# A change to a kernel

A Trainium2 kernel in Tile. Each change is traced through the code before it is run; then its result is given, and at the end why.

## The inputs

From the reference program:

~~~python
D_MODEL = 1024
BATCH = 1
SEQ = 256
DEPTH = 2
GRID_W = 64
CTX_LEN = 256
EPS = 1e-6
D_MIX = D_MODEL
W_POOL = D_MIX // 4
W_CONV = D_MIX // 4
W_NA = D_MIX // 4
W_SSD = D_MIX - W_POOL - W_CONV - W_NA
POOL_WINDOWS = (2, 4, 8, 16)
POOL_GROUP = W_POOL // len(POOL_WINDOWS)
CONV_K = 3
NA_HEADS = 4
NA_HEAD_DIM = W_NA // NA_HEADS
WIN_R = 8
WIN_C = 16
COL_BLOCK = 16
COL_BAND = 32
SSD_HEAD_DIM = 64
SSD_HEADS = W_SSD // SSD_HEAD_DIM
SSD_GROUPS = 2
SSD_STATE = 128
SSD_CONV_K = 3
SSD_CHUNK = 128
SSD_XBC = W_SSD + 2 * SSD_GROUPS * SSD_STATE
D_IN_PROJ = W_POOL + 3 * W_CONV + 3 * W_NA + W_SSD + SSD_XBC + 2 * SSD_HEADS
PROJ_SPLITS = (W_POOL, W_POOL + 3 * W_CONV, W_POOL + 3 * W_CONV + 3 * W_NA)
D_FF = 2816
N_EXPERTS = 8
TOP_K = 2
D_FF_EXPERT = 1408
kernel_name = 'hybrid_pool_conv_na_ssd_moe_dit'
~~~

The reference program's inputs, by name, type and shape:

~~~text
x: float32 [1, 256, 1024]
c: float32 [1, 1024]
ctx: float32 [1, 256, 1024]
c_ctx: float32 [1024]
w_ada: float32 [2, 1024, 6144]
b_ada: float32 [2, 6144]
g_mix: float32 [2, 1024]
g_ffn: float32 [2, 1024]
w_in: float32 [2, 1024, 2824]
w_out: float32 [2, 1024, 1024]
pool_w: float32 [2, 4, 64, 64]
pool_scale: float32 [2, 256]
conv_w: float32 [2, 3, 256]
na_rpb: float32 [2, 4, 15, 31]
ssd_conv_w: float32 [2, 3, 768]
ssd_conv_b: float32 [2, 768]
ssd_dt_bias: float32 [2, 2, 4]
ssd_a_log: float32 [2, 2, 4]
ssd_d: float32 [2, 4]
ssd_norm_g: float32 [2, 256]
ffn_w_gu: float32 [1, 1024, 5632]
ffn_w_down: float32 [1, 2816, 1024]
moe_router: float32 [1, 1024, 8]
moe_w_gu: float32 [1, 8, 1024, 2816]
moe_w_down: float32 [1, 8, 1408, 1024]
g_final: float32 [1024]
~~~

## The kernel

This version passes the check below. Parts that the changes do not touch are left out, as marked.

~~~python
from contextlib import ExitStack, contextmanager
import numpy as np
import concourse.bass as bass
import concourse.tile as tile
from concourse import mybir
F32 = mybir.dt.float32
F32R = mybir.dt.float32r
I32 = mybir.dt.int32
AF = mybir.ActivationFunctionType
OP = mybir.AluOpType
AX = mybir.AxisListType
P = 128
T = 512
NEG = -1.0e30
EPS = 1e-6
NEXP = 8
TCARGS = dict(schedule_with_timeline_sim=True)
NRAW = 5
NRAWA = (0, 2)
NRAWF = 10
PSB = dict(g=4, s=2, m=2)
TMPB = dict(t2=6, sd=4, sh=4, at=4)
NEARLY = 264
NSPLIT = 3
DFF = 2816
DFE = 1408
KORD = (4, 5, 6, 7, 0, 1, 2, 3)
OSLOT = ("xst", "Bt", "nab", "zs", None, None, "BT", "CT")
ADAFILL = (0, 1, 0, 1, 0, 1, 0, 1, 0, 1, 0, 1, 0, 1, 0, 1, 0, 0, 1, 1, 0, 0, 0, 2, 0, 0, 0, 0, 0, 0, 0, 0, 0, 0, 0, 0, 0, 0, 0, 0, 1, 1, 1, 0, 0, 1, 0, 0, 0, 1, 0, 0, 0, 1, 0, 0, 0, 0, 0, 0, 0, 2)
NATT = ((4, 4, 4, 4, 4, 4, 4, 4, 4, 4, 4, 4, 4, 4, 4, 4), (2, 2, 2, 2, 2, 2, 2, 2, 2, 2, 2, 2, 2, 2, 2, 2))
ATAGS = 'mmm'
G4 = 'gggg'
# ... lines 33 to 45 stand in the diff
DPS = 'sm'
ADAPIN = ((1,), (0, 1), (0, 1))
TASKS = {1: (0, 4), 6: (1,), 7: (2,), 8: (3,)}
CUTS = (1, 2)
LATER = 6
AHEAD = 16
MCOL = dict(z0=1792, z1=1920, q0=1024, q1=1152, k0=1280, k1=1408, xs0=2048, xs1=2176, B0=2304, B1=2432, C0=2560, C1=2688,
            pool0=0, pool1=128, h0=256, h1=384, bg0=512, bg1=640, cg0=768, cg1=896)
MFIRST = ("xs0", "xs1", "B0", "B1")
MORDER = (('C0', 'C1', 'z0', 'z1', 'q0', 'q1', 'k0', 'k1', 'h0', 'pool1', 'pool0', 'cg0', 'bg0', 'h1', 'cg1', 'bg1'), ('C0', 'C1', 'z1', 'z0', 'q1', 'k0', 'q0', 'k1', 'pool1', 'pool0', 'h0', 'cg0', 'bg0', 'h1', 'cg1', 'bg1'))
CONST = {}
def _const_pack():
    cols = []
    pos = 0
    def add(name, a):
        nonlocal pos
        a = np.asarray(a, np.float32).reshape(P, -1)
        CONST[name] = (pos, a.shape[1])
        pos += a.shape[1]
        cols.append(a)
    i = np.arange(P)
    add("sel", (i[:, None] % 32 == np.arange(8)[None, :]))
    add("ones", np.ones((P, P)))
    add("ident", np.eye(P))
    add("up", (i[:, None] <= i[None, :]))
    add("low", (i[:, None] >= i[None, :]))
    add("ups", (i[:, None] < i[None, :]))
    add("iota", np.broadcast_to(i[None, :], (P, P)))
    add("iota8", np.broadcast_to(np.arange(8)[None, :], (P, 8)))
    t = np.arange(256)
    inv = np.zeros((P, 2, 256), np.float32)
    for g, win in enumerate((2, 4, 8, 16)):
        lo = np.clip(t - win // 2, 0, 256)
        hi = np.clip(t - win // 2 + win, 0, 256)
        inv[(g % 2) * 64:(g % 2) * 64 + 64, g // 2, :] = (np.float32(1.0) / (hi - lo).astype(np.float32))[None]
    add("inv", inv)
    add("negf", np.where(i[:, None] <= i[None, :], 0.0, NEG))
    add("negr", np.where(i[:, None] >= i[None, :], 0.0, NEG))
    return np.concatenate(cols, axis=1).astype(np.float32)
CONST_ARR = np.ascontiguousarray(_const_pack())
SH_F = [("cvec", 16), ("bada", 96), ("gmix", 16), ("gffn", 16), ("gfin", 8), ("router", 64)]
LY_F = [("poolw", 256), ("pscale", 2), ("convw", 6), ("sconvw", 18), ("sconvb", 6), ("dtb", 8), ("alog", 8),
        ("ssdd", 256), ("ssdg", 256)]
# ... lines 89 to 105 left out
def pack_inputs(inp):
# ... lines 107 to 110 left out
    xx = np.concatenate([g["x"][0], g["ctx"][0]], axis=0)
# ... lines 112 to 117 left out
    put(sh, SH, "cvec", np.stack([feat(g["c"][0]), feat(g["c_ctx"])], axis=2))
    put(sh, SH, "bada", np.concatenate([feat(g["b_ada"][l]) for l in range(2)], axis=1))
    put(sh, SH, "gmix", np.concatenate([feat(g["g_mix"][l]) for l in range(2)], axis=1))
    put(sh, SH, "gffn", np.concatenate([feat(g["g_ffn"][l]) for l in range(2)], axis=1))
# ... lines 122 to 125 left out
    for l in range(2):
# ... lines 127 to 132 left out
        put(ly[l], LY, "convw", np.stack([feat(g["conv_w"][l, i]) for i in range(3)], axis=2))
        put(ly[l], LY, "sconvw", np.stack([feat(g["ssd_conv_w"][l, i]) for i in range(3)], axis=2))
# ... lines 135 to 152 left out
    for nt, ch in enumerate(ADA):
# ... lines 154 to 157 left out
    for i, n in enumerate(MFIRST):
        first[:, :, :, :, i, :] = wi[:, :, :, MCOL[n]:MCOL[n] + P].reshape(2, 4, 2, P, P).transpose(0, 1, 3, 2, 4)
    out["wi0"] = first.reshape(2, 4, P, 1024)
    vd = np.concatenate([wi[..., 1536:1792], wi[..., 2816:2824]], axis=3)
    out["wi1"] = np.ascontiguousarray(vd.reshape(2, 2, 4, P, 264).transpose(0, 1, 3, 2, 4)).reshape(2, 2, P, 1056)
    rest = np.empty((2, 16, P, 8, P), np.float32)
    for l in range(2):
        for i, n in enumerate(MORDER[l]):
# ... lines 166 to 183 left out
    out["fd"] = np.ascontiguousarray(np.concatenate(blocks, axis=0)).reshape(22, P, 1024)
# ... lines 185 to 191 left out
class Piece:
    def __init__(self, col, n, expert, whole):
        self.col, self.row, self.n, self.expert, self.whole = col, col % P, n, expert, whole
class Kern:
    def __init__(self, tc, a, dbg=None, stop=None):
        self.tc, self.nc, self.a, self.dbg = tc, tc.nc, a, dbg
        nc = self.nc
        self.V, self.A, self.G, self.E = nc.vector, nc.scalar, nc.gpsimd, nc.tensor
# ... lines 200 to 202 left out
        self.rank, self.nsel, self.flushaft, self.adaaft, self.mgu = None, 0, None, None, None
        self.adatag, self.lead, self.alead = "s", None, None
    def weights(self, ap, n=1024):
        return self.split(self.raw(ap, n, split=True), n)
    def split(self, r, n=1024):
        wh = self.splitp.tile([P, 1056], F32R, name="wh")
        wl = self.splitp.tile([P, 1056], F32R, name="wl")
        cuts = CUTS[self.ahead is not None]
        cut = n // cuts
        for i in range(cuts):
            h, lo = (t[:, i * cut:i * cut + cut] for t in (wh, wl))
# ... lines 214 to 225 left out
        return wh, wl
    def raw(self, ap, n=1024, parts=1, pool=None, split=False):
# ... lines 228 to 250 left out
        r = pool.tile([P, 1056], F32, name="raw")
# ... lines 252 to 269 left out
    def mm(self, out, l, r, start=True, stop=True):
        return self.E.matmul(out, l, r, start=start, stop=stop, skip_group_check=True)
# ... lines 272 to 287 left out
        return self.psum.tile([P, 512], F32, tag=tag, name=name, bufs=PSB[tag])
# ... lines 289 to 292 left out
    def small(self, n, name="sm", dt=F32):
        return self.smp.tile([P, n], dt, tag="sm%d" % n, name=name)
    def rsqrt(self, ms, n):
        V = self.V
        ti = self.small(n, "rsi", I32)
# ... lines 298 to 300 left out
        V.tensor_scalar(ti, ms.bitcast(I32), 1, None, op0=OP.logical_shift_right)
        if n == 2:
            V.tensor_scalar(mh, ms, -0.5, None, op0=OP.mult)
        V.tensor_scalar(y.bitcast(I32), ti, -1.0, float(0x5F3759DF), op0=OP.mult, op1=OP.add)
        for _ in range(3):
# ... lines 306 to 314 left out
    def hilo(self, pair, sl, src):
        self.A.activation(pair[:, 0, sl], src, AF.Copy)
        return self.V.tensor_tensor(pair[:, 1, sl], src, pair[:, 0, sl].bitcast(F32), op=OP.subtract)
# ... lines 318 to 325 left out
        self.V.tensor_scalar(chv, cv, 0.5, None, op0=OP.mult)
# ... lines 327 to 351 left out
    def ada_end(self, l, group, ev):
        n = len(group)
        o = self.ps(self.adatag, "adao")
        for q in range(4):
            m = self.mm(o[:, 2 * n * q:2 * n * q + 2 * n], ev[:, q * P:q * P + P], self.cst("sel")[:, 0:2 * n])
# ... lines 357 to 359 left out
        for i, nt in enumerate(group):
            self.ada_out(l, nt, o[:, 0:8 * n].rearrange("p (q i j) -> p q i j", i=n, j=2)[:, :, i])
    def ada_out(self, l, nt, ov):
# ... lines 363 to 365 left out
        for q0 in (0, 2):
            c0 = ch[q0]
            o = self.V.tensor_tensor(m[:, q0:q0 + 2, :], ov[:, q0:q0 + 2, :],
# ... lines 369 to 408 left out
    def rbcast(self, r, nt, after=None):
# ... lines 410 to 430 left out
    def normed(self, l, c0, rb, name):
        H, first, last = [], [], []
        for k in range(8):
# ... lines 434 to 436 left out
            fs, ls = [], []
            sl = [slice(j * 256, j * 256 + 256) for j in range(2)]
            for j, s in enumerate(sl):
                fs.append(self.V.scalar_tensor_tensor(h[:, s], self.x[:, k, s], ga[:, j:j + 1], rb[:, s],
                                                      op0=OP.mult, op1=OP.mult))
                hi = self.A.activation(H[k][:, 0, s], h[:, s], AF.Identity, bias=sh[:, j:j + 1])
            for j, s in enumerate(sl):
                ls.append(self.V.scalar_tensor_tensor(H[k][:, 1, s], h[:, s], sh[:, j:j + 1],
                                                      H[k][:, 0, s].bitcast(F32), op0=OP.add, op1=OP.subtract))
            first.append(fs)
            last.append(ls)
            if k == 0:
                self.inorder(fs)
                self.lead, self.alead = fs[-1], hi
            else:
                self.inorder(last[k - 2][-1:] * (k > 1) + fs + last[k - 1])
            yield H
    def three(self, out, w, c0, X, sl, start, stop):
        wh, wl = w
        s = slice(c0, c0 + P)
        first = self.mm(out, wh[:, s], X[:, 0, sl], start=start, stop=False)
        self.mm(out, wl[:, s], X[:, 0, sl], start=False, stop=False)
        self.mm(out, wh[:, s], X[:, 1, sl], start=False, stop=stop)
        return first
    def group4(self, src, X, sls, korder=range(8), w0=None):
        pst = [self.ps(t, "g4") for t in G4]
        for b in range(4):
            w = self.weights(src[b]) if b or not w0 else w0
            for kk in range(2):
                k = 2 * b + kk
                for m in range(4):
                    sl = sls[m]
                    n = sl.stop - sl.start
                    self.three(pst[m][:, :n], w, (kk * 4 + m) * P, X[korder[k]], sl, k == 0, k == 7)
        return pst
    def tile1(self, src, X, sl):
        p = self.ps("g", "g1")
        w = self.weights(src)
        n = sl.stop - sl.start
        for k in range(8):
            self.three(p[:, :n], w, k * P, X[k], sl, k == 0, k == 7)
        return p
    def setup(self, es):
        tc, nc = self.tc, self.nc
        self.persist = es.enter_context(tc.tile_pool(name="persist", bufs=1))
        self.smp = es.enter_context(tc.tile_pool(name="small", bufs=4))
        self.psum = es.enter_context(tc.tile_pool(name="psum", bufs=4, space=bass.MemoryType.PSUM))
        self.accp = es.enter_context(tc.tile_pool(name="accp", bufs=1))
        self.adap = es.enter_context(tc.tile_pool(name="adap", bufs=1))
        self.rawp = es.enter_context(tc.tile_pool(name="rawp", bufs=NRAW))
        self.splitp = es.enter_context(tc.tile_pool(name="splitp", bufs=NSPLIT))
# ... lines 488 to 506 left out
        V = self.V
# ... lines 508 to 522 left out
    def evac_conv(self, name, ps, n):
# ... lines 524 to 531 left out
        else:
            y = self.cy.rearrange("p s t -> p (s t)")
            self.V.tensor_tensor(y, ps[:, :n * 256], y, op=OP.mult)
            self.hilo(self.out(2 + c), slice(0, n * 256), y)
    def evac_pool(self, name, ps, n):
        i = int(name[-1])
        V = self.V
# ... lines 539 to 558 left out
        for h in range(2):
            r = slice(64 * h, 64 * h + 64)
# ... lines 561 to 570 left out
    def vdt(self, l, H):
        pst = [self.ps(t, "vps") for t in VT]
        for b in range(2):
            wh, wl = self.weights(self.a["wi1"][l, b], 1056)
            for kk in range(4):
                k = 4 * b + kk
                s = slice(kk * 264, kk * 264 + 264)
                for t in range(4):
                    ts = slice(t * P, t * P + P)
                    p = pst[t][:, 0:264]
                    self.mm(p, H[k][:, 0, ts], wh[:, s], start=k == 0, stop=False)
                    self.mm(p, H[k][:, 0, ts], wl[:, s], start=False, stop=False)
                    self.mm(p, H[k][:, 1, ts], wh[:, s], start=False, stop=k == 7)
# ... lines 584 to 592 left out
        self.V.scalar_tensor_tensor(zh, th, 1.0, zh, op0=OP.add, op1=OP.mult)
# ... lines 594 to 599 left out
    def attn(self, full):
        V, A = self.V, self.A
        def scores(ctx, c, qt):
# ... lines 603 to 606 left out
            for i in range(2):
                r = slice(64 * i, 64 * i + 64)
# ... lines 609 to 612 left out
        def stage1(ctx, h, qt, S):
# ... lines 614 to 618 left out
            if ctx:
                V.tensor_reduce(nm, S[:, :nk], axis=AX.X, op=OP.max, negate=True)
                A.activation(pr, S[:, :nk], AF.Exp, bias=nm, accum_out=sm)
            else:
# ... lines 623 to 625 left out
                V.tensor_reduce(nm, sb, axis=AX.X, op=OP.max, negate=True)
# ... lines 627 to 643 left out
        live = []
# ... lines 645 to 652 left out
        def pv(ctx, c):
# ... lines 654 to 664 left out
            self.hilo(self.out(4 + c), slice(o0, o0 + 256), op[:, :256])
# ... lines 666 to 685 left out
    def ssd(self, full):
        V, A, G = self.V, self.A, self.G
# ... lines 688 to 695 left out
        V.tensor_tensor(ab, ab, x, op=OP.max)
# ... lines 697 to 701 left out
        V.tensor_scalar(s, u, 2.0, None, op0=OP.add)
        V.reciprocal(s, s)
        V.tensor_tensor(s, s, u, op=OP.mult)
        q = sm(32, "dtq")
        V.tensor_tensor(q, s, s, op=OP.mult)
# ... lines 707 to 710 left out
        V.scalar_tensor_tensor(pl, pl, 1.0, s, op0=OP.add, op1=OP.mult)
        V.tensor_scalar(x, x, 0.0, None, op0=OP.max)
        dt = sm(32, "dt")
        V.scalar_tensor_tensor(dt, pl, 2.0, x, op0=OP.mult, op1=OP.add)
# ... lines 715 to 731 left out
        V.tensor_tensor(cs, cs, dt, op=OP.mult)
# ... lines 733 to 739 left out
        self.hilo(la2, slice(0, 32), la)
# ... lines 741 to 743 left out
        st = {}
# ... lines 745 to 781 left out
        def decay(c, d):
# ... lines 783 to 786 left out
            for h in range(4):
                s = slice(h * P, h * P + P)
# ... lines 789 to 792 left out
            for h in range(4):
                s = slice(h * P, h * P + P)
# ... lines 795 to 797 left out
        for c in (2, 3, 0, 1) if full else (0, 1):
            ts = slice(c * P, c * P + P)
# ... lines 800 to 805 left out
            gp = self.ps("s", "gram")
            for g in range(2):
                self.mm(gp[:, g * P:g * P + P], self.BT[:, g, ts], self.CT[:, g, ts])
            gm = self.tmp("gram", "sh")[:, :256]
            A.copy(gm, gp[:, :256])
# ... lines 811 to 829 left out
            for d in ds:
                for h in range(4):
                    s = slice(h * 64, h * 64 + 64)
# ... lines 833 to 843 left out
        for f in range(2):
# ... lines 845 to 847 left out
            self.hilo(self.out(6 + f), slice(0, nt * P), p[:, :nt * P])
    def mixer_first(self, l, acc, pre=None, fill=None):
        al = slice(0, T)
# ... lines 851 to 875 left out
    def slot(self, tag, n=None):
# ... lines 877 to 884 left out
    def mixer(self, l, full, first, fill):
# ... lines 886 to 888 left out
        V, A = self.V, self.A
        n = 2 if full else 1
        self.slots, self.O, self.n = {}, {}, n
# ... lines 892 to 900 left out
        al, la = slice(0, T), slice(0, 256 * n)
        for i, name in enumerate(MFIRST):
            self.evac_xbc(name, pst[i], 2)
        self.vdt(l, H)
        units, todo, ssd, attn = iter(()), set(MORDER[l]), True, True
        for i, name in enumerate(MORDER[l]):
# ... lines 907 to 919 left out
            todo.discard(name)
            if ssd and not todo & {"C0", "C1", "z0", "z1"}:
                ssd = self.ssd(full)
            if attn and not todo & {"q0", "q1", "k0", "k1"}:
                attn, units = None, self.attn(full)
            for _ in range(NATT[l][i]):
                next(units, None)
            fill()
        for _ in units:
# ... lines 929 to 947 left out
    def resid(self, l, c0, d, ps, n, acc=None):
        gt = self.modt[l, c0 + d]
        for j in range(n):
            s = slice(j * 256, j * 256 + 256)
            self.V.scalar_tensor_tensor(self.x[:, d, s], ps[:, s], gt[:, j:j + 1], self.x[:, d, s],
# ... lines 953 to 955 left out
    def ffn(self, l, acc, fill):
        self.adatag = FADA
        V, A = self.V, self.A
# ... lines 959 to 963 left out
        al = slice(0, T)
# ... lines 965 to 976 left out
        for gi, n in enumerate(FGROUPS):
# ... lines 978 to 1009 left out
    def route_chunk(self, k):
# ... lines 1011 to 1013 left out
        if k % 4 == 0:
            self.htr = [self.ps("sg"[k // 4], "httr") for _ in range(2)]
# ... lines 1016 to 1024 left out
    def moe_route(self, fill):
        V, A, E = self.V, self.A, self.E
        mp = self.moep
        self.ht = mp.tile([P, 2, 2, 1024], F32R, name="ht", bufs=1)
# ... lines 1029 to 1031 left out
        for n, shape, tag, bufs in late:
# ... lines 1033 to 1037 left out
        ones, ups = (mp.tile([P, P], F32R, name="r" + c, bufs=1) for c in ("ones", "ups"))
# ... lines 1039 to 1043 left out
        def s16(name):
            t = mp.tile([P, 16], F32, name=name, bufs=1)
            return t, t.rearrange("p (t e) -> p t e", t=2)
        def s64(name):
            t = mp.tile([P, 128], F32, tag="sorting", name=name, bufs=1)
            return t[:, 0:64].rearrange("p (i e) -> p i e", i=8), t.rearrange("p (t i e) -> p t i e", t=2, i=8)
        def s8(name):
            return mp.tile([P, 8], F32, name=name, bufs=1)
# ... lines 1052 to 1059 left out
        for j in range(2):
            mxv = mp.tile([P, 2], F32, name="topv%d" % j, bufs=1)
            turn.append(V.tensor_reduce(mxv, Lv, axis=AX.X, op=OP.max))
# ... lines 1063 to 1065 left out
            ix = mp.tile([P, 2], F32, name="topi%d" % j, bufs=1)
            turn.append(V.tensor_reduce(ix, eqv, axis=AX.X, op=OP.min))
# ... lines 1068 to 1073 left out
        mk = mp.tile([P, 16], F32R, name="emask", bufs=1)
        turn.append(V.tensor_tensor(mk, masks[0][0], masks[1][0], op=OP.add))
        self.flushaft = turn[-1]
        rp = self.ps("m", "rank")
# ... lines 1078 to 1094 left out
        q, _ = s64("longer")
        turn.append(V.tensor_tensor(q, key[:, None, :].to_broadcast([P, 8, 8]),
                                    key[:, :, None].to_broadcast([P, 8, 8]), op=OP.is_gt))
        sel, ops = self.select(0, rk)
        turn.append(ops.pop(0))
        pos = s8("lpos")
        turn.append(V.tensor_reduce(pos, q, axis=AX.X, op=OP.add))
        turn.append(ops.pop(0))
        oh = mp.tile([P, 64], F32, name="order", bufs=1)
# ... lines 1104 to 1106 left out
        def by_order(src, name):
            _, q = s64(name)
# ... lines 1109 to 1111 left out
            return x, xv, [a, V.tensor_reduce(xv, q, axis=AX.X, op=OP.add)]
        self.rank, rsv, ops = by_order(rkv, "ranks")
        turn += ops
        turn += self.select(0, self.rank, sel, 1)[1]
        for hh, t in LOORD[0]:
            parts(hh, t)
        q, _ = s64("oheid")
        turn.append(V.tensor_tensor(q, ohv, io8[:, None, :].to_broadcast([P, 8, 8]), op=OP.mult))
        eid = s8("eid")
        turn.append(V.tensor_reduce(eid, q, axis=AX.X, op=OP.add))
        eidi = mp.tile([P, 8], I32, name="eidi", bufs=1)
        turn.append(V.tensor_copy(eidi, eid))
        for hh, t in LOORD[1]:
            parts(hh, t)
        self.xslots = self.xslots + [self.early]
        self.eid = {0: 0}
        for i in range(1, 8):
            self.eid[i] = self.nc.values_load(eidi[0:1, i:i + 1], engines=[mybir.EngineType.SP], min_val=1, max_val=7)
        self.inorder(turn)
        sel = self.select_flat(0, sel)
        self.parts = {0: self.pieces(0)}
        self.moe_gather(self.parts[0], sel, True)
        self.ada_flush()
        e2 = mp.tile([P, 2], F32, name="ge2", bufs=1)
        V.tensor_tensor(e2, vals[1], vals[0], op=OP.subtract)
        A.activation(e2, e2, AF.Exp)
        g1 = mp.tile([P, 2], F32, name="gg1", bufs=1)
        V.tensor_scalar(g1, e2, 1.0, None, op0=OP.add)
        V.reciprocal(g1, g1)
        V.tensor_tensor(e2, e2, g1, op=OP.mult)
        gate, gv = s16("gate")
        t1, t1v = s16("gtmp")
        V.tensor_tensor(gv, masks[0][1], g1[:, :, None].to_broadcast([P, 2, 8]), op=OP.mult)
        V.tensor_tensor(t1v, masks[1][1], e2[:, :, None].to_broadcast([P, 2, 8]), op=OP.mult)
        V.tensor_tensor(gate, gate, t1, op=OP.add)
        self.gate, gsv, _ = by_order(gv, "gates")
        self.back = {0: self.moe_back(0, sel, 1)}
        self.dump("d_gate", gate)
        self.dump("d_rank", rk)
        cnt = s8("lcnt")
        V.tensor_copy(cnt, rp[:, 0:8])
        yield
        cap = s8("slots")
        for i in range(8):
            if i == 0 or CAPS[i] != CAPS[i - 1]:
                self.G.memset(cap[:, i:8], float(CAPS[i]))
        ov = s8("over")
        q, _ = s64("lens")
        self.inorder([self.glu, V.tensor_tensor(q, ohv, cnt[:, None, :].to_broadcast([P, 8, 8]), op=OP.mult)])
        V.tensor_reduce(ov, q, axis=AX.X, op=OP.add)
# ... lines 1162 to 1172 stand in the diff
            V.tensor_reduce(at, ky, axis=AX.X, op=OP.min)
            V.tensor_scalar(at, at, 64.0, None, op0=OP.add)
            oj = self.small(8, "ovo")
            V.tensor_scalar(oj, io8, at, None, op0=OP.is_equal)
            V.tensor_tensor(oj, oj, ov, op=OP.mult)
            V.tensor_tensor(ov, ov, oj, op=OP.subtract)
            ky = self.small(8, "ove")
            V.tensor_tensor(ky, eid, oj, op=OP.mult)
            V.tensor_reduce(nv[:, j:j + 1], ky, axis=AX.X, op=OP.add)
            for src, dst in ((restv, self.orank), (gsv, self.ogate)):
                pk = self.small(16, "ovp")
# ... lines 1184 to 1190 stand in the diff
        return src[:, t * 8 + i:t * 8 + i + 1]
    def select(self, g, rank, sel=None, n0=0):
        n = len(GROUPS[g])
        first = sel is None
        if first:
            self.nsel += 1
            if self.nsel % 2:
                sel = self.accp.tile([P, 2, 2, P], F32R, tag="acc", name="sel")
            else:
# ... lines 1200 to 1212 stand in the diff
        return sel, ops
    def select_flat(self, g, sel):
        return [sel[:, t, :len(GROUPS[g])].rearrange("p e s -> p (e s)") for t in range(2)]
    def one_hot(self, out, place, skip=0):
        return self.V.tensor_scalar(out, self.cst("iota")[:, :out.shape[-1]], float(skip + 1), place, op0=OP.add,
                                    op1=OP.is_equal)
    def select_back(self, sel, gates):
        n = len(gates)
        selT = self.moep.tile([P, 2, 256], F32R, name="selT", bufs=2)
        gs = self.moep.tile([P, 2], F32, name="gslot", bufs=2)
        gp = self.ps("m", "gsps")
        p = self.ps("m", "seltr")
# ... lines 1225 to 1234 stand in the diff
        return selT, gs
# ... lines 1236 to 1252 stand in the diff
        for ps in pieces:
            if ps[0].whole:
                t = self.moep.tile([P, 1, 8, P], F32, name="xgw" if last else "xgv", bufs=1)
            for c in ps:
                if not c.whole:
                    c.x = self.moep.tile([P, 2, 8, P], F32R, tag="xg", name="xg", bufs=2)[:, :, :, :c.n]
                else:
                    c.x = t[:, :, :, c.row:c.row + c.n]
        m = None
        for kp in range(4):
            p = self.ps("s", "gath")
            for i in range(2):
                k = 2 * kp + i
                for j, (q, t) in enumerate((q, t) for q in range(2) for t in range(2)):
                    prev, m = m, self.mm(p[:, i * n:i * n + n], self.ht[:, q, t, k * P:k * P + P], sel[t],
                                         start=j == 0, stop=j == 3)
                    if prev is not None:
                        self.inorder([prev, m])
                    elif self.mgu is not None:
                        self.inorder([self.mgu, m])
            pv = p[:, :2 * n].rearrange("p (k s) -> p k s", k=2)
            for c in sorted((c for ps in pieces for c in ps), key=lambda c: c.whole):
                src = pv[:, :, c.col:c.col + c.n]
                if c.whole:
                    sh = self.modt[1, 24 + 2 * kp, 2][:, :, 0:1].to_broadcast([P, 2, c.n])
                    self.V.tensor_tensor(c.x[:, 0, 2 * kp:2 * kp + 2], src, sh, op=OP.add)
                    continue
                for i in range(2):
                    k = 2 * kp + i
                    sh = self.modt[1, 24 + k][:, 0:1]
                    self.A.activation(c.x[:, 0, k], src[:, i], AF.Identity, bias=sh)
                    self.V.scalar_tensor_tensor(c.x[:, 1, k], src[:, i], sh, c.x[:, 0, k].bitcast(F32),
                                                op0=OP.add, op1=OP.subtract)
    def expert(self, eids, passes, ys, last=False):
        V, A, E = self.V, self.A, self.E
        mp, a = self.moep, self.a
        whole, split = set(), set()
        for pieces, _ in passes:
            if pieces[0].whole:
                w = mp.tile([P, 1, 11, P], F32, name="aTw" if last else "aTv", bufs=1)
            for c in pieces:
                (whole if c.whole else split).add(c.expert)
                if c.whole:
                    c.a = w[:, :, :, c.row:c.row + c.n]
                else:
                    c.a = mp.tile([P, 2, 11, P], F32R, name="aT", bufs=1)
        def trans(pieces, h, j, n):
            p = self.ps("m", "atr")
            for i in range(n):
                E.transpose(p[:, i * P:i * P + P], h[:, i * P:i * P + P], self.cst("ident"))
            src = p[:, :n * P].rearrange("p (f s) -> p f s", f=n)
            if pieces[0].whole:
                A.copy(w[:, 0, 2 * j:2 * j + n], src)
                return
            a, = (c.a for c in pieces)
            A.copy(a[:, 0, 2 * j:2 * j + n], src)
            V.tensor_tensor(a[:, 1, 2 * j:2 * j + n], src, a[:, 0, 2 * j:2 * j + n].bitcast(F32), op=OP.subtract)
        def blocks(gu, *at):
            ws = {}
            for e in eids:
                if gu and self.w0:
                    ws[e] = None, self.w0.pop(0)
                    continue
                nt, b = at
                if gu:
                    ap = a["mg0"][self.eid[e], nt, b] if nt < 5 else a["mg1"][self.eid[e], b]
                    n, parts = 1024, 1
                elif last:
                    n = min(2, 11 - nt)
                    ap = a["md"][self.eid[e], nt:nt + n, :, b * 512:b * 512 + 512].rearrange("f p c -> p f c")
                    n, parts = n * 512, n
                else:
                    ap, n, parts = a["md"][self.eid[e], nt], 1024, 1
                r = self.raw(ap, n, parts, split=e not in whole)
# ... lines 1327 to 1345 stand in the diff
            ps = [self.ps("g", "mgu") for _ in passes]
            for b in range(8 // kb):
                ws = blocks(True, nt, b)
                for p, (pieces, _) in zip(ps, passes):
                    for kk in range(kb):
                        k = b * kb + kk
                        products(p[:, :2 * hw], pieces, lambda c: c.x[:, :, k], ws,
                                 slice(kk * 2 * hw, kk * 2 * hw + 2 * hw), k == 0, k == 7)
                if (last or b % 2) and b < 8 // kb - 1:
                    yield
            for p, (pieces, _) in zip(ps, passes):
                th = self.tmp("mth")[:, :hw]
                A.activation(th, p[:, :hw], AF.Tanh, scale=0.5)
                V.scalar_tensor_tensor(th, th, 1.0, p[:, :hw], op0=OP.add, op1=OP.mult)
                self.glu = V.scalar_tensor_tensor(th, th, 0.5, p[:, hw:2 * hw], op0=OP.mult, op1=OP.mult)
                trans(pieces, th, nt, hw // P)
            yield
        def gated(y, h, p, gate):
            s = slice(h * 512, h * 512 + 512)
            A.activation(y[:, 0, s], p, AF.Copy, scale=gate)
            V.scalar_tensor_tensor(y[:, 1, s], p, gate, y[:, 0, s].bitcast(F32), op0=OP.mult, op1=OP.subtract)
        def out_tile():
            return mp.tile([P, 2, 1024], F32R, name="ymoe", bufs=2)
        if last:
            pieces, gate = passes[0]
            ys += [mp.tile([P, 2, 512], F32R, tag="ymoe", name="ylast", bufs=2),
                   mp.tile([P, 512], F32, tag="aT", name="ylast1", bufs=1)]
            for h in range(2):
                p = self.ps("g", "mdn")
                for f in range(11):
                    if f % 2 == 0:
                        ws = blocks(False, f, h)
                    products(p, pieces, lambda c: c.a[:, :, f], ws, slice(f % 2 * 512, f % 2 * 512 + 512), f == 0, f == 10)
                    if f % 2:
                        yield
                for q in range(2):
                    s = slice(q * 256, q * 256 + 256)
                    y = self.tmp("yg")[:, :256] if h == 0 else ys[1][:, s]
                    self.ylast = V.scalar_tensor_tensor(y, p[:, s], gate(), self.rowg[:, 2 * h + q],
                                                        op0=OP.mult, op1=OP.mult)
                    if h == 0:
                        self.hilo(ys[0], s, y)
                yield
            return
        py = [[self.ps("g", "mdn") for h in range(2)] for _ in passes]
        for f in range(11):
            ws = blocks(False, f, 0)
            for pys, (pieces, _) in zip(py, passes):
                for h in range(2):
                    products(pys[h], pieces, lambda c: c.a[:, :, f], ws, slice(h * 512, h * 512 + 512), f == 0, f == 10)
            if f % 2:
                yield
        for pys, (_, gate) in zip(py, passes):
            ys.append(out_tile())
            for h in range(2):
                gated(ys[-1], h, pys[h], gate())
    def moe_scatter(self, ys, selT, pairs=range(4)):
        for dp in pairs:
            p = self.ps("s", "scat")
            for i in range(2):
                d = 2 * dp + i
                s = slice(d * P, d * P + P)
                pr = [(y[:, part, s], st) for y, st in zip(ys, selT) for part in range(2)]
                for n, (l, r) in enumerate(pr):
# ... lines 1410 to 1415 left out
    def moe_prep(self, g, gather=True):
        sel = self.select_flat(g, self.select(g, self.rank)[0])
        if gather:
            self.parts[g] = self.pieces(g)
            self.moe_gather(self.parts[g], sel)
        self.back[g] = self.moe_back(g, sel)
    def moe_job(self, g, which, ys, back, last=False):
# ... lines 1423 to 1425 left out
        for pieces, _ in passes:
            eids += [c.expert for c in pieces if c.expert not in eids]
        return self.expert(eids, passes, ys, last)
    def moe(self, later):
        n = len(GROUPS) - 1
        step, ys, to, ylast = 0, [], [], []
        last = self.moe_job(0, (1,), ylast, n, True)
        for g, which, back in JOBS:
            for _ in self.moe_job(g, which, ys, g):
                if step == LATER:
                    next(later)
                if step in PREPS:
                    self.moe_prep(PREPS[step])
                for _ in range(LAST.count(step)):
# ... lines 1440 to 1445 left out
        for _ in range(22 - len(LAST)):
# ... lines 1447 to 1449 left out
        V, A = self.V, self.A
        selT = self.back[n][0][:, 0]
# ... lines 1452 to 1455 left out
        def scatter(h):
            for t in range(2):
                l = selT[:, t * P:t * P + P]
                if h:
                    mms = [self.mm(self.xt[h][t][:, s], l.bitcast(F32), ylast[1][:, s], start=False, stop=s.start > 0)
                           for s in (slice(0, 256), slice(256, 512))]
                else:
                    mms = [self.mm(self.xt[h][t], l, ylast[0][:, i], start=False, stop=i == 1) for i in range(2)]
                self.inorder([self.turned[h][t], self.mgu] + mms)
                self.mgu = mms[-1]
# ... lines 1466 to 1475 left out
        tasks = {0: lambda: self.row(self.rowg, lambda h: self.modt[1, 40 + 4 * h, 4], "s"),
                 1: lambda: self.turn_tokens(0), 2: lambda: scatter(0), 3: lambda: self.turn_tokens(1),
                 4: lambda: self.row(self.rowf, lambda h: self.shv("gfin")[:, 4 * h:4 * h + 4], "g")}
        for i in range(12):
            next(last)
            for j in TASKS.get(i, ()):
                tasks[j]()
        for t in range(2):
            y, x = (self.halves(v) for v in (self.xg[:, t], self.xt[0][t]))
            self.inorder([self.ylast, V.tensor_tensor(y, x, self.rowf[:, 0:2], op=OP.mult)])
        scatter(1)
        self.final(ms)
    def square(self, src, total):
        self.A.activation(self.tmp("fsq")[:, :src.shape[-1]], src, AF.Square, accum_out=total)
    def to_tokens(self):
        self.xslots = []
        self.rowg, self.rowf = self.x[:, 0:4, 256:512], self.x[:, 4:8, 256:512]
        self.xt, self.turned = [], []
    def row(self, row, col, tag):
        for h in range(2):
            p = self.ps(tag, "rows")
            hi = self.small(4, "rowh", F32R)
            lo = self.small(4, "rowl", F32R)
            self.V.tensor_copy(hi, col(h))
            self.V.tensor_tensor(lo, col(h), hi.bitcast(F32), op=OP.subtract)
            for i, c in enumerate((hi, lo)):
                d = self.tpool.tile([P, 544], F32R, tag="t2", name="diag", bufs=TMPB["t2"])[:, :512]
                self.V.tensor_tensor(d.rearrange("p (a b) -> p a b", a=4), self.cst("ident")[:, None, :].to_broadcast([P, 4, P]),
                                     c.bitcast(F32)[:, :, None].to_broadcast([P, 4, P]), op=OP.mult)
                m = self.mm(p, self.ones, d, start=i == 0, stop=i == 1)
                self.inorder([self.mgu, m])
            self.A.copy(row[:, 2 * h:2 * h + 2], p.rearrange("p (a b) -> p a b", a=2))
    def turn_tokens(self, h):
        self.xt.append([self.ps("sm"[h], "xtok") for _ in range(2)])
        self.turned.append([])
        for t in range(2):
            ms = [self.mm(self.xt[h][t][:, i * P:i * P + P], self.x[:, 4 * h + i, t * P:t * P + P], self.cst("ident"),
                          start=i == 0, stop=False) for i in range(4)]
            self.inorder([self.mgu] + ms)
            self.turned[h].append(ms[-1])
    def moe_more(self, j, eid):
        sel = self.accp.tile([P, 2, 2, P], F32R, tag="acc", name="selo")[:, :, 0]
# ... lines 1518 to 1524 stand in the diff
        ys = []
        for _ in self.expert([8 + j], [([c], lambda: gs[:, 0:1])], ys):
            pass
        for h in range(2):
            for t in range(2):
                p = self.ps("s", "scat")
                for i in range(2):
                    self.mm(p, selT[:, 0, t * P:t * P + P], ys[0][:, i, h * 512:h * 512 + 512], start=i == 0, stop=i == 1)
                y, x = (v.rearrange("p (a b) -> p a b", a=2) for v in (self.tmp("yg")[:, :512], p))
                self.V.tensor_tensor(y, x, self.rowg[:, 2 * h:2 * h + 2], op=OP.mult)
                self.V.tensor_tensor(self.kept(h, t), self.kept(h, t), y, op=OP.add)
    def kept(self, h, t):
        return self.x[:, 4 * t + 2 * h:4 * t + 2 * h + 2, :256]
    def halves(self, v):
        return v.rearrange("p (a b) -> p a b", a=2)
    def final(self, ms=None):
        V = self.V
        kept = ms is None
        if kept:
            ss, ms = self.small(4, "fss"), self.small(2, "fms")
            for h in range(2):
                for t in range(2):
                    sq = self.halves(self.tmp("fsq")[:, :512])
                    V.tensor_tensor(sq, self.kept(h, t), self.kept(h, t), op=OP.mult)
                    V.tensor_reduce(ss[:, 2 * h + t:2 * h + t + 1], sq, axis=AX.XY, op=OP.add)
            V.tensor_scalar(ms, ss[:, 0:2], 1.0 / 1024, EPS, op0=OP.mult, op1=OP.add)
            V.scalar_tensor_tensor(ms, ss[:, 2:4], 1.0 / 1024, ms, op0=OP.mult, op1=OP.add)
        r = self.rsqrt(ms, 2)
        def store(t, c, y):
            self.nc.sync.dma_start(out=self.a["out"][t, :, c:c + y.shape[-1]], in_=y)
        if not kept:
            for c in (0, 256):
                y = self.xg[:, 1, c:c + 256]
                V.tensor_scalar(y, y, r[:, 1:2], None, op0=OP.mult)
                store(1, c, y)
            last = self.A.activation(self.xg[:, 0], self.xg[:, 0], AF.Copy, scale=r[:, 0:1])
            store(0, 0, self.xg[:, 0])
        for h in range(0 if kept else 1, 2):
            for t in range(2):
                y = self.rawp.tile([P, 1056], F32, name="raw")[:, :512]
                V.scalar_tensor_tensor(self.halves(y), self.kept(h, t) if kept else self.halves(self.xt[h][t]), r[:, t:t + 1],
                                       self.rowf[:, 2 * h:2 * h + 2], op0=OP.mult, op1=OP.mult)
# ... lines 1567 to 1571 left out
    def run(self):
        tc, nc, a = self.tc, self.nc, self.a
        with ExitStack() as es:
            self.setup(es)
            acc = self.accp.tile([P, T], F32, name="acc")
            todo = iter([(l, g, i) for l, g in ADAGROUPS for i in range(len(g))])
            turns = iter(ADAFILL)
            def fill():
                self.ada_flush()
                for _ in range(next(turns)):
                    self.ada(*next(todo))
            with tc.tile_pool(name="act", bufs=8) as self.act:
                with tc.tile_pool(name="layp", bufs=1) as self.layp:
                    with tc.tile_pool(name="raw0", bufs=16) as raw0:
                        def ada0(b):
                            self.ada(0, (b,), 0, raw0)
                            self.ada_flush()
                        for k in range(0, 8, 2):
                            nc.sync.dma_start(out=self.x[:, k:k + 2, :],
                                              in_=a["xt"][:, k * T:k * T + 2 * T].rearrange("p (k t) -> p k t", k=2))
                        nc.sync.dma_start(out=self.shared, in_=a["shv"])
                        nc.sync.dma_start(out=self.consts[:, :NEARLY], in_=a["consts"][:, :NEARLY])
                        self.silu_c()
                        for k in range(8):
                            self.sumsq(acc, self.x[:, k, :], k)
                        first = self.mixer_first(0, acc, ada0)
                        o = CONST["negf"][0]
                        nc.sync.dma_start(out=self.consts[:, NEARLY:], in_=a["consts"][:, NEARLY:o])
                        neg = self.tmp("neg")[:, :2 * P]
                        nc.sync.dma_start(out=neg, in_=a["consts"][:, o:])
                        self.constr = self.layp.tile([P, 5 * P], F32R, name="constr")
                        o = CONST["ident"][0]
                        self.A.activation(self.constr[:, :3 * P], self.consts[:, o:o + 3 * P], AF.Copy)
                        self.A.activation(self.constr[:, 3 * P:], neg, AF.Copy)
                    self.load_layer(0)
                    with tc.tile_pool(name="mix", bufs=1) as self.mix, self.more_raw("rawa", NRAWA[0]):
                        acc = self.mixer(0, True, first, fill)
                    self.dump("d_x1", self.x)
                    self.load_layer(1)
                    with tc.tile_pool(name="aTp", bufs=6) as self.atp, self.more_raw("rawf", NRAWF):
                        acc = self.ffn(0, acc, fill)
                        self.dump("d_x2", self.x)
                        self.adatag = "s"
                        first = self.mixer_first(1, acc, fill=fill)
                    with tc.tile_pool(name="mix2", bufs=1) as self.mix, self.more_raw("rawb", NRAWA[1]):
                        self.acc = self.mixer(1, False, first, fill)
                    self.dump("d_x3", self.x)
                with tc.tile_pool(name="moep", bufs=1) as self.moep:
# ... lines 1620 to 1633 stand in the diff
        if j:
            with more.Else():
                self.final()
_INS = ["shv", "consts", "xt", "lyv", "nab", "ada", "wi0", "wi1", "wi2", "wo", "fg0", "fg1", "fd", "mg0", "mg1", "md"]
def kernel(**inputs):
    import concourse.bacc as bacc
    from concourse.bass_utils import run_bass_kernel_spmd
    packed = pack_inputs(inputs)
    nc = bacc.Bacc("TRN2", target_bir_lowering=False, num_devices=1)
    arrays, aps = {}, {}
    for name in _INS:
        v = packed[name]
        arrays["in_%s_dram" % name] = v
        aps[name] = nc.dram_tensor("in_%s_dram" % name, v.shape, mybir.dt.from_np(v.dtype), kind="ExternalInput").ap()
    aps["out"] = nc.dram_tensor("out_0_dram", (2, P, 1024), F32, kind="ExternalOutput").ap()
    with tile.TileContext(nc, **TCARGS) as tc:
        Kern(tc, aps).run()
    r = run_bass_kernel_spmd(nc, [arrays], core_ids=[0])
    o = np.asarray(r.results[0]["out_0_dram"])
    return o.reshape(1, 256, 1024)
~~~

## The check

Each version is built for the chip and then run in the instruction-level simulator with its race detector on. The run must end, and the outputs must be finite and agree with the reference within bounds. A version can fail by a data race, a semaphore race, a deadlock, NaN or inf, wrong values, a read of memory that it has not written, or a refusal by the build. The simulator fills memory that was never written with NaN and refuses most reads of bytes that still belong to an earlier tile. Tile gives a tile its slot at its first write; tiles of one tag take their slots in the order in which the code first writes them, while other ready work may be reordered; a deadlock over slots is found when the kernel is built.

## Change 1, to the kernel above

~~~diff
--- before.py
+++ after.py
@@ -33,13 +33,15 @@
 ADAGROUPS = ((0, (4, 5, 6, 7)), (0, (8, 9, 10, 11)), (1, (0, 1)), (1, (2, 3)), (1, (4, 5, 6)), (1, (7, 8, 9)), (1, (10, 11)))
 FADA = 'm'
 FGROUPS = (6, 6, 6, 4)
-CAPS = (128, 192, 128, 128, 128, 64, 64, 64)
-PASSES = (((0, 0), (0, 64)), ((1, 0), (1, 64)), ((1, 128), (7, 0)), ((2, 0), (2, 64)), ((3, 0), (3, 64)),
-          ((4, 0), (4, 64)), ((5, 0), (6, 0)))
-GROUPS = ((0, 6), (3,), (1, 2), (4, 5), (6,))
-JOBS = ((0, (0,), 0), (1, (0,), 1), (2, (0, 1), 1), (3, (0,), 0), (3, (1,), 1))
-PREPS = {8: 1, 26: 2, 44: 3}
-LAST = (3, 8, 8, 8, 9, 10, 13, 15, 16, 16, 19, 22, 22, 22, 24, 28, 53, 55, 60)
+CAPS = (128, 160, 128, 128, 96, 64, 32, 32)
+PASSES = (((0, 0, 128),), ((1, 0, 128),), ((1, 128, 32), (4, 0, 96)), ((2, 0, 128),), ((3, 0, 128),),
+          ((5, 0, 64), (6, 0, 32), (7, 0, 32)))
+QUART = 32
+NOV = 4
+GROUPS = ((0, 5), (3,), (1, 2), (4,), (5,))
+JOBS = ((0, (0,), 0), (1, (0,), 1), (2, (0, 1), 1), (3, (0,), 1))
+PREPS = {8: 1, 24: 2, 40: 3}
+LAST = (3, 6, 9, 12, 15, 17, 19, 21, 24, 27, 30, 33, 36, 39, 42, 45, 48, 51, 54, 57, 60)
 NW0 = 3
 LOORD = (((0, 1),), ((1, 0), (1, 1)))
 VT = 'sggg'
@@ -1162,11 +1164,11 @@
         V.tensor_tensor(ov, ov, cap, op=OP.is_gt)
         rest, restv = s16("restq")
         self.inorder([self.glu, V.tensor_tensor(restv, rsv, cap[:, None, :].to_broadcast([P, 2, 8]), op=OP.subtract)])
-        nv = mp.tile([P, 4], F32, name="overf", bufs=1)
-        V.tensor_reduce(nv[:, 3:4], ov, axis=AX.X, op=OP.add)
-        self.orank = mp.tile([P, 3, 2], F32, name="orank", bufs=1)
-        self.ogate = mp.tile([P, 3, 2], F32, name="ogate", bufs=1)
-        for j in range(3):
+        nv = mp.tile([P, NOV + 1], F32, name="overf", bufs=1)
+        V.tensor_reduce(nv[:, NOV:NOV + 1], ov, axis=AX.X, op=OP.add)
+        self.orank = mp.tile([P, NOV, 2], F32, name="orank", bufs=1)
+        self.ogate = mp.tile([P, NOV, 2], F32, name="ogate", bufs=1)
+        for j in range(NOV):
             ky = self.small(8, "ovk")
             V.scalar_tensor_tensor(ky, ov, -64.0, io8, op0=OP.mult, op1=OP.add)
             at = self.small(1, "ova")
@@ -1184,7 +1186,7 @@
                 pv = pk.rearrange("p (t e) -> p t e", t=2)
                 V.tensor_tensor(pv, src, oj[:, None, :].to_broadcast([P, 2, 8]), op=OP.mult)
                 V.tensor_reduce(dst[:, j, :], pv, axis=AX.X, op=OP.add)
-        self.novi = mp.tile([P, 4], I32, name="overi", bufs=1)
+        self.novi = mp.tile([P, NOV + 1], I32, name="overi", bufs=1)
         V.tensor_copy(self.novi, nv)
         yield
     def column(self, src, t, i):
@@ -1200,13 +1202,11 @@
                 sel = self.adap.tile([P, 2, 2, P], F32R, tag="adaev", name="sel")
         ops = []
         for i in range(n0, 1 if first and not self.rank else n):
-            (ia, oa), (ib, ob) = PASSES[GROUPS[g][i]]
             for t in range(2):
-                if ia == ib:
-                    ops.append(self.one_hot(sel[:, t, i, :], self.column(rank, t, ia), oa))
-                else:
-                    ops.append(self.one_hot(sel[:, t, i, 0:64], self.column(rank, t, ia), oa))
-                    ops.append(self.one_hot(sel[:, t, i, 64:128], self.column(rank, t, ib), ob))
+                c = 0
+                for e, skip, w in PASSES[GROUPS[g][i]]:
+                    ops.append(self.one_hot(sel[:, t, i, c:c + w], self.column(rank, t, e), skip))
+                    c += w
         if self.mgu is not None:
             self.inorder([self.glu, ops[0]])
         self.lead = ops[-1]
@@ -1225,10 +1225,12 @@
         for i in range(n):
             for t in range(2):
                 st = sel[t][:, i * P:i * P + P].bitcast(F32)
-                w = P // len(gates[i])
-                for h, gt in enumerate(gates[i]):
-                    hs = slice(h * w, h * w + w)
-                    self.mm(gp[hs, i:i + 1], st[:, hs], gt[t], start=t == 0, stop=t == 1)
+                c = 0
+                for w, gt in gates[i]:
+                    u = w if w == P else QUART
+                    for _ in range(w // u):
+                        self.mm(gp[c:c + u, i:i + 1], st[:, c:c + u], gt[t], start=t == 0, stop=t == 1)
+                        c += u
                 self.E.transpose(p[:, i * 256 + t * P:i * 256 + t * P + P], st, self.cst("ident"))
         self.V.tensor_copy(gs[:, :n], gp[:, 0:n])
         self.A.copy(selT[:, :n, :], p[:, :n * 256].rearrange("p (e t) -> p e t", e=n))
@@ -1236,17 +1238,16 @@
     def moe_back(self, g, sel, n=2):
         gates = []
         for p in GROUPS[g][:n]:
-            ids = [i for i, _ in PASSES[p]]
-            gates.append([[self.column(self.gate, t, i) for t in range(2)] for i in (ids if ids[0] != ids[1] else ids[:1])])
+            gates.append([(w, [self.column(self.gate, t, e) for t in range(2)]) for e, _, w in PASSES[p]])
         return self.select_back(sel, gates)
     def pieces(self, g):
         out = []
         for n, p in enumerate(GROUPS[g]):
-            (ia, _), (ib, _) = PASSES[p]
-            if ia == ib:
-                out.append([Piece(n * P, P, ia, False)])
-            else:
-                out.append([Piece(n * P + 64 * h, 64, i, True) for h, i in enumerate((ia, ib))])
+            out.append([])
+            c = n * P
+            for e, _, w in PASSES[p]:
+                out[-1].append(Piece(c, w, e, w < P))
+                c += w
         return out
     def moe_gather(self, pieces, sel, last=False):
         n = sel[0].shape[-1]
@@ -1327,19 +1328,16 @@
                 ws[e] = r, self.split(r) if e in split else None
             return ws
         def product(out, c, x, w, s, start, stop):
-            out = out[c.row:c.row + c.n]
             if c.whole:
-                return [lambda: self.mm(out, x[:, 0], w[0][:, s], start=start, stop=stop)]
+                return [self.mm(out[c.row + q:c.row + q + QUART], x[:, 0, q:q + QUART], w[0][:, s], start=start, stop=stop)
+                        for q in range(0, c.n, QUART)]
             wh, wl = (t[:, s] for t in w[1])
-            return [lambda: self.mm(out, x[:, 0], wh, start=start, stop=False),
-                    lambda: self.mm(out, x[:, 0], wl, start=False, stop=False),
-                    lambda: self.mm(out, x[:, 1], wh, start=False, stop=stop)]
+            return [self.mm(out, x[:, 0], wh, start=start, stop=False),
+                    self.mm(out, x[:, 0], wl, start=False, stop=False),
+                    self.mm(out, x[:, 1], wh, start=False, stop=stop)]
         def products(out, pieces, get, ws, s, start, stop):
-            todo = [product(out, c, get(c), ws[c.expert], s, start, stop) for c in pieces]
-            for i in range(3):
-                for fs in todo:
-                    if i < len(fs):
-                        self.mgu = fs[i]()
+            for c in pieces:
+                self.mgu = product(out, c, get(c), ws[c.expert], s, start, stop)[-1]
         for nt in range(6):
             hw = 256 if nt < 5 else P
             kb = 2 if nt < 5 else 4
@@ -1518,7 +1516,7 @@
         for t in range(2):
             self.one_hot(sel[:, t, :], self.orank[:, j, t:t + 1])
         sl = [sel[:, t, :] for t in range(2)]
-        selT, gs = self.select_back(sl, [[[self.ogate[:, j, t:t + 1] for t in range(2)]]])
+        selT, gs = self.select_back(sl, [[(P, [self.ogate[:, j, t:t + 1] for t in range(2)])]])
         c = Piece(0, P, 8 + j, False)
         self.eid[8 + j] = eid
         self.moe_gather([[c]], sl)
@@ -1620,14 +1618,14 @@
                     later = self.moe_route(fill)
                     next(later)
                     self.moe(later)
-                    nov = nc.values_load(self.novi[0:1, 3:4], min_val=0, max_val=3)
+                    nov = nc.values_load(self.novi[0:1, NOV:NOV + 1], min_val=0, max_val=NOV)
                     self.moe_over(0, nov)
     def moe_over(self, j, nov):
         nc = self.nc
         with self.tc.If(nov > j) as more:
             eid = nc.values_load(self.novi[0:1, j:j + 1], engines=[mybir.EngineType.SP], min_val=0, max_val=7)
             self.moe_more(j, eid)
-            if j < 2:
+            if j < NOV - 1:
                 self.moe_over(j + 1, nov)
             else:
                 self.final()
~~~

### Trace

1. The hunks in the diff's order.
 - Constants: `CAPS`, `PASSES` as (expert, skip, width) triples, `QUART`, `NOV`, `GROUPS`, `JOBS`, `PREPS`, `LAST`. These set the issue order of every MoE tile: tags `g`, `m`, `s`, `raw`, `xg`, `selT`, `ymoe`.
 - `nv`, `orank`, `ogate` and `novi` grow from 3 overflow slots to 4.
 - `select` writes one-hots of the given widths.
 - `select_back` splits the gate matmuls into 32-row pieces of bank `gp`.
 - `moe_back` and `pieces` use the triples.
 - `product`/`products` issue 32-row matmuls piece by piece.
 - `moe_more` passes the new gate form.
 - The last hunk recurses to `NOV`.

2. Pass widths. The sums are 128, 128, 32+96, 128, 128 and 64+32+32, so `sel[:, t, i, c:c + w]` fills all 128 columns each time. Expert 1 takes ranks 0..127 and then 128..159 with `skip` 128, which matches cap 160. The caps of 4 (96), 5 (64), 6 and 7 (32) match their widths. Every byte of `sel` is written before it is read.

3. Is a 32-row output legal at every start? The starts are 0, 32, 64 and 96. The Trainium skill's TensorE page gives those as the column tile positions, with the output at partitions `32j:32j+32`. The stationary slice `x[:, 0, q:q + QUART]` has 32 columns, and a 96-wide piece at row 32 becomes three such tiles. Legal.

4. Does a `start` clear another group's bits? The PSUM page states that the clear covers the bank times the written quadrants. In `products` each 32-row tile owns its quadrant and starts only at k == 0, over the same column range. In `select_back` column i finishes t=0 and t=1 in a quadrant before i+1 starts there, and the transposes use the other tile `p`. The sums survive.

5. Overflow bookkeeping. `nv` has NOV+1 = 5 columns: j = 0..3 are written in the loop, and column 4 by the reduce into `nv[:, NOV:NOV + 1]`. All are written before `V.tensor_copy(self.novi, nv)`. The recursion `j < NOV - 1` stops at j = 3. How many experts overflow depends on the data, but nothing here shows an unwritten read.

6. Yield counts. A normal job gives 2 yields for each of nt 0..4, one for nt 5, and 5 in the down phase (f = 1,3,5,7,9), so 16. Four jobs make steps 0..63: job 0 is 0–15, job 1 is 16–31, job 2 is 32–47, job 3 is 48–63. The last job's up phase yields 4 times for nt 0..4 and twice for nt 5, so 22. `LAST` has 21 entries, and `range(22 - len(LAST))` supplies one more. Its down phase has 12 yields, matching `range(12)`. The counts agree.

7. `PREPS` at 8, 24 and 40. Step 24 is index 8 of job 1, before its `trans` of nt 4 and nt 5, which need tag `m` (2 banks). Its `selT` is the third of 2 bufs. If the third field of `JOBS` means "scatter now", as its two-output rhythm suggests, that copy waits for the scatter after job 1, so `seltr` keeps one `m` bank. Can `trans` still run? `gsps` is freed by `V.tensor_copy(gs[:, :n], ...)`, whose `gslot` is free once job 0's `gated` calls are done. One `m` bank then remains for `atr`, which takes one at a time. That is slower, with no cycle. At 40, `xg` needs the slot of group 1, whose up phase ended by step 26. That is free too.

8. Tag `g`: `PSB` gives 4 banks. How many are live at once? Normal up phase: one `mgu` per pass. Normal down phase: `py = [[self.ps("g", "mdn") for h in range(2)] for _ in passes]`, two per pass. The last job holds one `mgu` bank from b=0 of an nt until its gating reads it, across its own yields. Jobs 0, 1 and 3 have one pass, so 2+1 = 3 in the down phase. Job 2 is `(2, (0, 1), 1)` with two passes: 2+1 = 3 in the up phase, but 4+1 = 5 in the down phase if the last job is in the middle of an nt.

9. Is it in the middle of one? Job 2's up phase yields at steps 32–42, and `py` is first written between 42 and 43. `LAST` entries up to 42: 3, 6, 9, 12, 15, 17, 19, 21, 24, 27, 30, 33, 36, 39, 42, so 15 advances. Four make one nt, so advances 13 (step 36), 14 (39) and 15 (42) have done b = 0, 1, 2 of nt 3, and the 16th comes at step 45. The bank written at step 36 is still open when `py` needs four. In the earlier `LAST`, 16 entries were at or below 28 and the next was 53, so nt 3 was complete and no bank was held during job 2.

10. Can reordering run the 16th advance first? It sits after f=5 of job 2's down phase. Its b=3 matmuls need three new `raw` tiles (experts 5, 6 and 7). Earlier in code order, f = 0..5 take two raws each for experts 1 and 4, 12 in all. At f=0, pass 0 takes two `g` banks and pass 1's h=0 takes the third free one. Pass 1's h=1 has no bank, because the last job holds the fourth. That product reads both raws (expert 1's 32 rows and expert 4's 96 rows), so neither raw is released. The same holds for f=1, and a first raw of f=2 makes five, which is `NRAW`.

11. Could other raw slots save it? `raw` has left-out lines and `self.xslots` may add some; the printed lines show no `more_raw` pool opened around the MoE phase. Experts 1 and 4 are in `whole`, as are 5, 6 and 7, so all these raws are asked for with `split=False`. Fifteen live raws would be needed before the 16th advance could load. Five plus a few extra slots fall short, so the held bank waits for raws, the raws wait for pass 1 h=1, and that product waits for the held bank.

12. Remaining places. `ymoe` holds at most two at a time. The three raws per block of the last job fit 5 slots on their own. `Piece(c, w, e, w < P)` gives `row` 32 and 96 where expected. Nothing further fails.

13. Weighing. The arithmetic of widths, quadrants and flags closes. The cycle of steps 8–11 follows from code order and slot counts on any schedule, and is met at the build. Only a much larger hidden raw pool would break it. The forecast is a deadlock over the `g` banks and `raw` slots.

Verdict before the run: it deadlocks (chance of passing: 8 in 100).

### Result

The version deadlocked.

~~~text
DeadlockException: Deadlock detected!
Tile rowh_10597 (needed by I-10599, InstTensorCopy from kernel.py::1497) is waiting for a slot of tag 'sm4' of pool 'small' (bufs=4); all of that tag's slots are held by rowh_10573, rowh_10585, rowl_10574, rowl_10586.
Tile raw_9640 (needed by I-9641, InstDMACopy from kernel.py::259) is waiting for a slot of tag 'raw' (without tag= or offset=, a tile's tag is its name) of pool 'rawp' (bufs=5); all of that tag's slots are held by raw_9494, raw_9502, raw_9518, raw_9526, raw_9638.
Tile mdn_9493 (needed by I-9514, InstMatmult from kernel.py::273) is waiting for a slot of tag 'g' of pool 'psum' (bufs=4); all of that tag's slots are held by mdn_9490, mdn_9491, mdn_9492, mgu_8993.
If the tiles on a line above must be live at the same time, raise bufs= for their tag or give some of them another tag.
  line 1647, in kernel: with tile.TileContext(nc, **TCARGS) as tc:
~~~

## Trying a fix

Steps 8 to 10 found it: `mgu_8993`, the last job's bank for nt 3, and `mdn_9490` to `mdn_9492` fill tag `g`, so `mdn_9493` has none. The sixteenth advance, queued at step 45, waits for `raw_9640`. It must come before job 2's `py`.

~~~diff
--- before.py
+++ after.py
@@ -42,5 +42,5 @@
 JOBS = ((0, (0,), 0), (1, (0,), 1), (2, (0, 1), 1), (3, (0,), 1))
 PREPS = {8: 1, 24: 2, 40: 3}
-LAST = (3, 6, 9, 12, 15, 17, 19, 21, 24, 27, 30, 33, 36, 39, 42, 45, 48, 51, 54, 57, 60)
+LAST = (3, 6, 9, 12, 15, 17, 19, 21, 24, 27, 30, 33, 36, 39, 42, 42, 48, 51, 54, 57, 60)
 NW0 = 3
 LOORD = (((0, 1),), ((1, 0), (1, 1)))
~~~

Sixteen advances by step 42 close nt 3 and free its bank before `py` takes four. The seventeenth comes at step 48, after job 2's down phase, and job 3 then needs 2+1 banks. `LAST` keeps 21 entries, so the 22 advances stay. The `rowh` line looks like a consequence. A fault in left-out scatter lines, or one in values that the build error hid, is the remaining risk. Chance of passing: 77 in 100.

The patched version passed the check.

The run confirms that one changed entry, the sixteenth advance at 42 instead of 45, lets the build order the program and the check pass, with the seventeenth at 48 as before; the patched version was not run on a chip. The patch cures the fault and gives up the last job's interleaving with job 2's down phase. "It must come before job 2's `py`" is too strong: moving advances 13 to 15 after step 47 would also leave no bank held.

## Why change 1 failed

A bank held by one generator across its yields counts against every other generator that uses the tag. `PSB` gives `g` four banks, and the two-pass down phase of job 2 must write all four before it can release the raws of f=0. With too few raw slots left for the advance that ends the nt, the last job must hold no `g` bank there, as at the end of an nt. The earlier `LAST` ensured that: 16 entries at or below 28, then none until 53.

On a chip. The build stops while the instructions are being ordered, so no program exists and nothing reaches a chip.

The trace in hindsight. Steps 8 and 9 decided it, and step 10 gave the way back from the raws to the bank; the message bears them out.

Step 10 is false in one detail: by the numbering, the fifth `raw` held is not the first of f=2 but the first raw of the sixteenth advance.

Step 11's guess about extra slots is borne out too. The eight raws of f=2 to f=5 come earlier in code order and are not among the holders, so they likely went to slots of left-out lines. Five and eight make thirteen, short of fifteen.

Step 7's reading of the third field of `JOBS` and step 12's `ymoe` limit rested on left-out lines. The passing run shows no deadlock there, but does not prove the reading. Step 5's count of overflowing experts stays data-dependent, and the patched version keeps `NOV = 4`.

To carry over. When a schedule table interleaves two generators that share a tag, here one of PSUM banks, count at each multi-bank allocation how many banks the other generator still holds between its yields, and check whether its next advance needs slots that the blocked work keeps.
